# A change to a kernel

A Trainium2 kernel in Tile. Each change is traced through the code before it is run; then its result is given, and at the end why.

## The inputs

From the reference program:

~~~python
D_MODEL = 1024
BATCH = 1
SEQ = 1024
DEPTH = 1
DEC_BATCH = 1
DEC_SEQ = 64
PAST_LEN = 512
CHUNK = 64
Q_BLOCK = 128
GLA_HEADS = 4
GLA_DK = D_MODEL // 2 // GLA_HEADS
GLA_DV = D_MODEL // GLA_HEADS
GLA_QK = GLA_HEADS * GLA_DK
GLA_V = GLA_HEADS * GLA_DV
GLA_GATE_RANK = 16
GLA_GATE_TEMP = 16.0
SB_HEADS = 8
SB_DH = D_MODEL // SB_HEADS
SB_W = SB_HEADS * SB_DH
D_FF = 2816
LN_EPS = 1e-5
DN_ALPHA = (2 * DEPTH) ** 0.25
DN_BETA = (8 * DEPTH) ** -0.25
SPLITS = (GLA_QK, GLA_QK, GLA_V, GLA_V, GLA_GATE_RANK, SB_W, SB_W, SB_W, D_MODEL, D_MODEL)
D_IN = sum(SPLITS)
SPLIT_POINTS = tuple(int(v) for v in np.cumsum(SPLITS)[:-1])
kernel_name = 'gla_stickbreaking_macaron_deepnorm_stream'
_drawn_inputs = setup_inputs
def setup_inputs(seed: int = 0) -> dict:
    key = jax.random.key(seed)
    ks = iter(jax.random.split(key, 32))
    def nrm(shape, scale):
        return jax.random.normal(next(ks), shape, jnp.float32) * scale
    L = DEPTH
    return {
        'x_prompt': nrm((BATCH, SEQ, D_MODEL), 1.0),
        'x_sample': nrm((DEC_BATCH, DEC_SEQ, D_MODEL), 1.0),
        'state_gla': nrm((L, DEC_BATCH, GLA_HEADS, GLA_DK, GLA_DV), 1.0),
        'cache_sb_k': nrm((L, DEC_BATCH, PAST_LEN, SB_HEADS, SB_DH), 1.0),
        'cache_sb_v': nrm((L, DEC_BATCH, PAST_LEN, SB_HEADS, SB_DH), 1.0),
        'ffn1_w_in': nrm((L, D_MODEL, 2 * D_FF), D_MODEL ** -0.5),
        'ffn1_w_out': nrm((L, D_FF, D_MODEL), D_FF ** -0.5 * DN_BETA),
        'ln1_g': 1.0 + nrm((L, D_MODEL), 0.02),
        'ln1_b': nrm((L, D_MODEL), 0.02),
        'w_in': nrm((L, D_MODEL, D_IN), D_MODEL ** -0.5),
        'w_gla_gate_up': nrm((L, GLA_GATE_RANK, GLA_QK), GLA_GATE_RANK ** -0.5),
        'b_gla_gate': nrm((L, GLA_QK), 0.1),
        'g_gla_norm': 1.0 + nrm((L, GLA_HEADS, GLA_DV), 0.02),
        'w_gla_o': nrm((L, GLA_V, D_MODEL), GLA_V ** -0.5),
        'w_sb_o': nrm((L, SB_W, D_MODEL), SB_W ** -0.5),
        'w_out': nrm((L, D_MODEL, D_MODEL), D_MODEL ** -0.5 * DN_BETA),
        'ln2_g': 1.0 + nrm((L, D_MODEL), 0.02),
        'ln2_b': nrm((L, D_MODEL), 0.02),
        'ffn2_w_in': nrm((L, D_MODEL, 2 * D_FF), D_MODEL ** -0.5),
        'ffn2_w_out': nrm((L, D_FF, D_MODEL), D_FF ** -0.5 * DN_BETA),
        'ln3_g': 1.0 + nrm((L, D_MODEL), 0.02),
        'ln3_b': nrm((L, D_MODEL), 0.02),
    }
def setup_inputs(seed=0):
    import zlib
    import numpy as np
    out = dict(_drawn_inputs(seed))
    spreads = {}
    factors = {'cache_sb_k': 98.4,
     'g_gla_norm': 70.292,
     'ln2_g': 2.814,
     'ln2_b': 2.841,
     'ln3_g': 25.734,
     'ln3_b': 23.91,
     'cache_sb_v': 6.162}
    for name, (base, spread) in spreads.items():
        noise = np.random.default_rng([zlib.crc32(name.encode()), seed]).standard_normal(out[name].shape)
        drawn = base * np.exp(spread * noise) if base else spread * noise
        out[name] = __import__('jax').numpy.asarray(drawn.astype(out[name].dtype))
    for name, factor in factors.items():
        out[name] = (out[name] * factor).astype(out[name].dtype)
    return out
~~~

## The kernel

This version passes the check below. Parts that the changes do not touch are left out, as marked.

~~~python
from contextlib import ExitStack
from itertools import chain
import numpy as np
import concourse.bacc as bacc
import concourse.bass as bass
import concourse.tile as tile
from concourse import mybir
from concourse._compat import with_exitstack
from concourse.bass_utils import run_bass_kernel_spmd
from concourse.masks import make_identity
F32 = mybir.dt.float32
F32R = mybir.dt.float32r
# ... lines 13 to 16 left out
DRAM = bass.MemoryType.DRAM
P = 128
D = 1024
KT = D // P
TP = 1024
TS = 64
T = TP + TS
PAST = 512
DFF = 2816
NH = DFF // P
# ... lines 27 to 30 left out
HW = 272
NP = NH // 2
# ... lines 33 to 55 left out
def drain(gen, us=None):
    for got in gen:
        if us is not None:
            us -= got
            if us <= 0:
                return
# ... lines 62 to 78 left out
    y_out, k_out, v_out, gla_p, gla_s,
):
    nc = tc.nc
    cp = ctx.enter_context(tc.tile_pool(name="cp", bufs=1))
    dr = ctx.enter_context(tc.tile_pool(name="dr", bufs=1, space=DRAM))
    pst = ctx.enter_context(tc.tile_pool(name="pst", bufs=1, space=PSUM))
    def open_pool(name, **kw):
        pool = tc.tile_pool(name=name, bufs=1, reuse_waits="tile", **kw)
        return pool.__enter__(), lambda: pool.__exit__(None, None, None)
    d_h = dr.tile([D, T], F32, name="d_h")
    d_oa = dr.tile([D, T], F32, name="d_oa")
# ... lines 90 to 96 stand in the diff
    make_identity(nc, ident)
    ones = cp.tile([P, P], F32, name="ones")
    nc.gpsimd.memset(ones, 1.0 / D)
    eps = cp.tile([P, 1], F32, name="eps")
# ... lines 101 to 106 stand in the diff
        t = pool.tile([P, TW[0]], F32, name=tag, tag=tag, bufs=bufs[tag])
        return t[:, :w]
    def mmps():
        return pm.tile([P, 512], F32, name="mm", tag="mm", bufs=3)
    def stps():
        return pst.tile([P, 512], F32, name="st", tag="st")
    def vec(i):
        return vc[:, i : i + 1]
    NATT = 3
    def load_vectors():
        nc.sync.dma_start(out=vc, in_=vecs)
    def gla_constants():
        nc.sync.dma_start(out=wup[:16, :], in_=w_up)
        nc.sync.dma_start(out=wup[16:, :], in_=w_up)
        wlr = wp.tile([P, 1024], F32, name="raw", tag="raw", bufs=3)
        wlr = wlr[:, : KT * 16].rearrange("p (k m) -> p k m", m=16)
# ... lines 123 to 137 left out
    def wraw(src, r0, c0):
        raw = wp.tile([P, 1024], F32, name="raw", tag="raw", bufs=3)
        rv = raw.rearrange("p (k m) -> p k m", m=256)
        nc.sync.dma_start(
            out=rv,
            in_=src[r0 : r0 + 512, c0 : c0 + 256].rearrange("(k p) m -> p k m", p=P),
        )
        return rv
    def wslot():
        wh = wp.tile([P, 1024], F32R, name="wh", tag="wh", bufs=4)
        wl = wp.tile([P, 1024], F32R, name="wl", tag="wl", bufs=4)
        return wh, wl
    def wsplit(oh, ol, src):
        nc.scalar.copy(oh, src)
        nc.gpsimd.tensor_tensor(ol, src, f32(oh), op=ALU.subtract)
    def wpair(src, c0):
        raws = [wraw(src, 0, c0), wraw(src, 512, c0)]
        out = []
        for j in range(2):
            wh, wl = wslot()
            wh = wh.rearrange("p (k m) -> p k m", m=P)
            wl = wl.rearrange("p (k m) -> p k m", m=P)
            for h in range(2):
                ks = slice(4 * h, 4 * h + 4)
                wsplit(wh[:, ks, :], wl[:, ks, :], raws[h][:, :, j * P : (j + 1) * P])
            out.append((wh, wl))
        return out
    def wtile(src, c0):
        raw = wp.tile([P, 1024], F32, name="raw", tag="raw", bufs=3)
        rv = raw.rearrange("p (k m) -> p k m", m=P)
        nc.sync.dma_start(out=rv, in_=src[:, c0 : c0 + P].rearrange("(k p) m -> p k m", p=P))
        wh, wl = wslot()
        wh = wh.rearrange("p (k m) -> p k m", m=P)
        wl = wl.rearrange("p (k m) -> p k m", m=P)
        for ks in (slice(0, 4), slice(4, 8)):
            wsplit(wh[:, ks, :], wl[:, ks, :], rv[:, ks, :])
        return wh, wl
    def whalves(src, c0, r0s=(0, 512)):
        out = []
        for r0 in r0s:
            rv = wraw(src, r0, c0)
            wh, wl = wslot()
            wh = wh.rearrange("p (k m) -> p k m", m=256)
            wl = wl.rearrange("p (k m) -> p k m", m=256)
            wsplit(wh, wl, rv)
            out.append((wh, wl))
        return out
    def aslot(name, w):
        th = ap.tile([P, KT, 384], F32R, name=name + "h", tag=name + "h")
        tl = ap.tile([P, KT, 384], F32R, name=name + "l", tag=name + "l")
        return th[:, :, :w], tl[:, :, :w]
    def mm3(ps, wts, act, w):
        wh, wl = wts
        xh, xl = act
        for k in range(KT):
            nc.tensor.matmul(ps[:, :w], wh[:, k, :], xh[:, k, :], start=(k == 0), stop=False)
            nc.tensor.matmul(ps[:, :w], wh[:, k, :], xl[:, k, :], start=False, stop=False)
            nc.tensor.matmul(ps[:, :w], wl[:, k, :], xh[:, k, :], start=False, stop=(k == KT - 1))
    def layer_norm(w, acc, gi, bi, emit, waits):
# ... lines 197 to 203 stand in the diff
        for m in range(2, 5):
            nc.vector.tensor_add(s, s, acc[:, m, :])
        nc.gpsimd.tensor_tensor(sp, acc[:, 5, :], acc[:, 6, :], op=ALU.add)
        nc.gpsimd.tensor_tensor(sp, sp, acc[:, 7, :], op=ALU.add)
        nc.vector.tensor_add(s, s, sp)
        yield waits[0]
        mean = stat([s])
        parts = []
        for m in range(KT):
            nc.vector.tensor_tensor(acc[:, m, :], acc[:, m, :], mean, op=ALU.subtract)
            sq = tmp(w, "s" if m in (0, 5) else "sq")
            nc.scalar.activation(sq, acc[:, m, :], AF.Square)
            if m in (0, 5):
                parts.append(sq)
            elif m < 5:
                nc.vector.tensor_add(parts[0], parts[0], sq)
            else:
                nc.gpsimd.tensor_tensor(parts[1], parts[1], sq, op=ALU.add)
        yield waits[1]
        nc.vector.tensor_add(parts[0], parts[0], parts[1])
        var = stat(parts[:1])
# ... lines 225 to 227 left out
        for m in range(KT):
            nc.vector.scalar_tensor_tensor(
                acc[:, m, :], acc[:, m, :], vec(gi + m), rstd, op0=ALU.mult, op1=ALU.mult
            )
            nc.scalar.activation(acc[:, m, :], acc[:, m, :], AF.Identity, bias=vec(bi + m))
            emit(m)
    H = [None, None, None]
    def gate_tiles(c0, dst, pairs):
        wts = [wpair(w_in, c0 + pairs[0] * 256)]
        def run():
            for i, mp in enumerate(pairs):
                w2 = wts.pop() if i == 0 else wpair(w_in, c0 + mp * 256)
                for c, (t0, w) in reversed(list(enumerate(CHUNKS))):
                    for j in range(2):
                        m = 2 * mp + j
# ... lines 243 to 250 left out
    def token_major(c0, evac, cs=ALLC):
        hv = whalves(w_in, c0)
        for ti, (t0, n, c, i) in enumerate(TT):
            if c not in cs:
                continue
            ps = mmps()
            hh, hl = H[c]
            for k in range(KT):
                wh, wl = hv[k // 4]
                wh, wl = wh[:, k % 4, :], wl[:, k % 4, :]
                a, b = hh[:, k, i : i + n], hl[:, k, i : i + n]
                nc.tensor.matmul(ps[:n, :256], a, wh, start=(k == 0), stop=False)
                nc.tensor.matmul(ps[:n, :256], b, wh, start=False, stop=False)
                nc.tensor.matmul(ps[:n, :256], a, wl, start=False, stop=(k == KT - 1))
# ... lines 265 to 271 stand in the diff
        xa, xa_close = open_pool("xa")
        xb, xb_close = open_pool("xb")
        pq, pq_close = open_pool("pq", space=PSUM)
        p1, p1_close = open_pool("p1", side="right")
        if second:
# ... lines 277 to 283 stand in the diff
            nc.scalar.copy(wh, src)
            eng.tensor_tensor(wl, src, f32(wh), op=ALU.subtract)
            return wh, wl
        def in_forms(A):
            def add(a, b):
                t = ws.tile([P, 4, P], F32, name="sm", tag="sm", bufs=2)
                nc.vector.tensor_tensor(t, a, b, op=ALU.add)
                return t
            a11, a12, a21, a22 = A
            yield wform(a11, 4, nc.gpsimd)
            yield wform(a12, 4, nc.gpsimd)
            s1 = add(a21, a22)
            s2 = add(a11, s1)
            yield wform(s2, 4, nc.vector)
            yield wform(s1, 4, nc.vector)
            f7 = wform(add(a11, a21), 4, nc.vector)
            nc.vector.tensor_tensor(s2, s2, a12, op=ALU.add)
            yield f7
            yield wform(a22, 4, nc.gpsimd)
            yield wform(s2, 4, nc.vector)
        def behind(ins, other):
            tc.add_manual_dep(
                ins.ins,
                other.ins.name,
                mybir.DependencyInfo(mybir.DependencyClass.NoSync, mybir.DependencyReason.DATA),
                reason="order of issue",
            )
        def ahead(gen, n):
# ... lines 312 to 314 left out
            def pull():
                if not done[0]:
                    try:
                        q.append(next(gen))
                    except StopIteration:
                        done[0] = True
            for _ in range(n):
                pull()
            while q:
                yield q.popleft()
                pull()
# ... lines 326 to 332 stand in the diff
            return load_in(j, 0) + load_in(j, 1)
        def xc_tile(c, i, dtype=F32R):
            return ((xb, xa) if second else (xa, xb))[c].tile([P, 2, 4 * HW], dtype, name=f"xc{i}", tag=f"xc{i}")
        XC, raws = {0: {}, 1: {}}, {0: {}, 1: {}}
        for c in range(2):
            for i in range(NPROD):
                if i in (2, 3):
                    raws[c][i] = xc_tile(c, i, F32)
                else:
# ... lines 342 to 348 stand in the diff
            i, h = RAW[j, t]
            return raws[c][i][:, h, :]
        def split(hi, lo, src, eng):
            nc.scalar.copy(hi, src)
# ... lines 353 to 361 stand in the diff
            if i is None:
                hi, lo = b12[c]
            else:
                hi, lo = XC[c][i][:, 0, :], XC[c][i][:, 1, :]
            split(hi, lo, raw_x(c, j, t), eng)
        def combine_x(c, lo_eng):
            sub = ALU.subtract
            parts = []
            for k in range(2):
                ks = slice(k * 2 * HW, (k + 1) * 2 * HW)
                r11, r12, r21, r22 = (raw_x(c, j, t)[:, ks] for j in range(2) for t in range(2))
                tags = (("s1", 1), ("u2", 1), ("u3", 1), ("v", 1)) if k else (("g2", 1),) + (("ht", 3),) * 3
                n1, t3, t2, t4 = (
                    p1.tile([P, 2, HW], F32, name=t, tag=t, bufs=n).rearrange("p a b -> p (a b)") for t, n in tags
                )
                nc.vector.tensor_tensor(n1, r11, r12, op=sub)
                nc.vector.tensor_tensor(t3, r22, r12, op=sub)
                nc.vector.tensor_tensor(t2, r22, n1, op=ALU.add)
                nc.vector.tensor_tensor(t4, t2, r21, op=sub)
                parts.append((ks, n1, t3, t2, t4))
            for i in (2, 3):
                XC[c][i] = xc_tile(c, i)
            for ks, n1, t3, t2, t4 in parts:
                hi, lo = XC[c][2][:, 0, ks], XC[c][2][:, 1, ks]
                nc.scalar.mul(hi, t2, -1.0)
                nc.vector.scalar_tensor_tensor(lo, t2, -1.0, f32(hi), op0=ALU.mult, op1=sub)
                for i, t in ((3, n1), (4, t3), (5, t4)):
                    split(XC[c][i][:, 0, ks], XC[c][i][:, 1, ks], t, lo_eng)
        def ev(tag):
            return p1.tile([P, 2, HW], F32, name=tag, tag=tag)
# ... lines 392 to 398 stand in the diff
        def mm4(o, w, xh, xl, start, stop):
            kw = dict(skip_group_check=True)
            wh, wl = w
            for k in range(4):
# ... lines 403 to 428 stand in the diff
            b = None
            s1, u2, u3, g1, g2, v = (ev(n) for n in ("s1", "u2", "u3", "g1", "g2", "v"))
            for i in range(NPROD):
                w = next(forms)
                if i in (1, 3):
                    b = pq.tile([P, 2, 512], F32, name="qb", tag="qb", bufs=2)
                bank = a if i in (0, 2, 4, 5) else b
                for c in range(2):
                    t = XC[c][i]
                    mm4(bank[:, c, :HW], w, t[:, 0, :], t[:, 1, :], start=i in (0, 1, 3), stop=True)
                ps = bank[:, :, :HW]
                if i == 0:
                    nc.scalar.copy(s1, ps)
                elif i == 1:
                    nc.vector.tensor_tensor(g1, s1, ps, op=ALU.add)
                    nc.scalar.activation(g1, g1, AF.Silu)
                elif i == 2:
                    nc.scalar.copy(u2, ps)
                elif i == 4:
                    nc.scalar.copy(u3, ps)
                    nc.vector.tensor_tensor(v, u3, b[:, :, :HW], op=ALU.add)
                elif i == 5:
                    nc.vector.scalar_tensor_tensor(h[:, 0], g1, -0.5, ps, op0=ALU.mult, op1=ALU.mult)
                elif i == 6:
# ... lines 453 to 456 left out
        queued = []
        def hidden_forms(p):
            lo = hid.pop(2 * p)
            send = []
            def flush():
                while send:
                    i, st = send.pop()
                    d = nc.scalar.dma_start(out=d_f[i][:, :, p, :], in_=f32(st).rearrange("p (c e) -> p c e", c=2))
                    if queued:
                        behind(d, queued[-1])
# ... lines 467 to 473 stand in the diff
                    nc.vector.scalar_tensor_tensor(
                        v[:, :, 1, :], src, -1.0, f32(v[:, :, 0, :]), op0=ALU.mult, op1=ALU.subtract
                    )
                else:
                    nc.scalar.copy(v[:, :, 0, :], src)
                    nc.gpsimd.tensor_tensor(v[:, :, 1, :], src, f32(v[:, :, 0, :]), op=ALU.subtract)
                send.append((i, st))
            def two(a, b, op):
                t = p1.tile([P, 2, HW], F32, name="ht", tag="ht", bufs=3)
                nc.vector.tensor_tensor(t, a, b, op=op)
# ... lines 484 to 490 left out
            hi = hid.pop(2 * p + 1)
# ... lines 492 to 506 left out
        def a_tile(ij, mp, pool=None):
            name = "a%d%d%d" % (*ij, mp)
            A[ij, mp] = (pool or f2).tile([P, NP * P], F32, name=name, tag=name)
        def load_a(ij, mp, pool=None):
            if (ij, mp) not in A:
                a_tile(ij, mp, pool)
            r0 = ((2 * ij[0] + ij[1]) * 4 + mp) * P
            return tc.keep_in_program_order(nc.sync.dma_start(out=A[ij, mp], in_=w_u[r0 : r0 + P, :]))
        def load_block(ij):
            for mp in range(4):
                load_a(ij, mp)
        def load_hf(c, s, part):
            i = ORDER[c][s]
            if (c, s) not in hf:
                par = (7 * c + s) % 2
                hf[c, s] = f2.tile([P, NP, 2, HW], F32R, name=f"hf{par}", tag=f"hf{par}")
            t = hf[c, s].rearrange("p k h w -> p k (h w)")
            return tc.keep_in_program_order(
# ... lines 525 to 572 stand in the diff
        up = load_in(0, 1)
        forms = []
        forms.append(wform(gate[0], 4, nc.gpsimd))
        plain_x(0, 0, 0, nc.vector)
        forms.append(wform(gate[1], 4, nc.gpsimd))
        plain_x(0, 1, 0, nc.vector)
# ... lines 579 to 597 stand in the diff
            plain_gate_up(1, 0, forms)
# ... lines 599 to 618 stand in the diff
        f2, f2_close = open_pool("f2")
        pq, pq_close = open_pool("pq", space=PSUM)
        whole = slice(0, NP)
        for mp in (2, 3):
            load_a((0, 0), mp)
        for ij in ((0, 1), (1, 1)):
            for mp in range(4):
                a_tile(ij, mp)
# ... lines 627 to 633 stand in the diff
        def settle():
            drain(pend)
            p1_close()
            acp, acp_close = open_pool("acp", side="right")
            for c in (1, 0):
                acc[c] = acp.tile([P, KT, 2 * HW], F32, name=f"acc{c}", tag=f"acc{c}")
            lnp, lnp_close = open_pool("lnp", side="right")
            if not second:
# ... lines 642 to 649 stand in the diff
            fresh = [[True] * 4, [True] * 4]
            for c in range(2):
                seen = set()
                def onto(m, h, ps, op):
                    a = acc[c][:, m, h * HW : (h + 1) * HW]
                    if (m, h) not in seen:
                        seen.add((m, h))
                        nc.vector.scalar_tensor_tensor(a, a, ALPHA, ps, op0=ALU.mult, op1=op)
                    else:
                        nc.vector.tensor_tensor(a, a, ps, op=op)
                for s, i in enumerate(ORDER[c]):
                    if (c, s) != (0, 0) and (c, s) != (1, 6):
                        load_hf(*((c, s + 1) if s < 6 else (1, 0)), whole)
# ... lines 663 to 670 stand in the diff
                            if u < 8:
                                next(pend, None)
                            elif u == 8:
                                closers.extend(settle())
                        wh, wl = next(wforms)
                        if k0 == 0:
                            if on_a:
                                if banks[mp] is None:
                                    banks[mp] = pq.tile([P, 512], F32, name=f"a{mp}", tag=f"a{mp}")
                                bank = banks[mp]
                            else:
                                bank = pq.tile([P, 512], F32, name="b", tag="b", bufs=3)
                        if on_a:
                            bank = banks[mp]
                        o = bank[:, :HW]
                        acc_on = on_a and not new
                        for k in range(kn):
                            kk = k0 + k
                            kw = dict(skip_group_check=True)
                            xh, xl = t[:, kk, 0, :], t[:, kk, 1, :]
                            nc.tensor.matmul(o, wh[:, k, :], xh, start=(kk == 0 and not acc_on), stop=False, **kw)
                            nc.tensor.matmul(o, wh[:, k, :], xl, start=False, stop=False, **kw)
                            nc.tensor.matmul(o, wl[:, k, :], xh, start=False, stop=(kk == NP - 1), **kw)
                        if not second and (c, s) == (1, 6) and k0 + kn == NP and mp >= 2:
                            late.append((2 * mp + 1, o))
                        elif k0 + kn == NP:
                            m = 2 * mp
                            add, sub = ALU.add, ALU.subtract
                            if i == 0:
                                if c == 0:
                                    onto(m, 0, o, add)
                                else:
                                    onto(m, 1, o, add)
                                    onto(m + 1, 0, o, sub)
                                    onto(m + 1, 1, o, sub)
                            elif i == 1:
# ... lines 707 to 712 stand in the diff
                            elif i == 4:
                                onto(m + 1, 0, o, sub)
                                onto(m + 1, 1, o, sub)
                            elif i == 5:
                                onto(m + 1, 0, o, sub)
                            else:
                                onto(m, 1, o, add)
                        yield c, cost(3 * kn, HW)
        closers = []
        allouts = outs()
        first = []
        for c, us in allouts:
            if c == 1:
                first.append(us)
                break
        fill = chain(first, (us for _, us in allouts))
        return dict(
            ws=ws, pq=pq, pq_close=pq_close, f2_close=f2_close, pre_close=pre_close, ws_close=ws_close,
            acc=acc, late=late, fill=fill, closers=closers,
# ... lines 732 to 734 left out
    acc, late, fill = ff["acc"], ff["late"], ff["fill"]
    H = [None, None, None]
    X = [None, None, None]
    class View:
        def __init__(self, t0, w):
            self.c = t0 // (2 * HW)
            self.t0, self.w = t0 - self.c * 2 * HW, w
        def __getitem__(self, idx):
            _, m, _ = idx
            return acc[self.c][:, m, self.t0 : self.t0 + self.w]
    def norm1(t0, w, emit, waits):
        yield from layer_norm(w, View(t0, w), V_LN1G, V_LN1B, emit, waits)
        for m in range(0, KT, 4):
            nc.sync.dma_start(
                out=d_h[m * P : (m + 4) * P, t0 : t0 + w].rearrange("(k p) w -> p k w", p=P),
                in_=View(t0, w)[:, slice(m, m + 4), :],
            )
    def split1(t0, w, m, lo_eng):
# ... lines 753 to 755 left out
        src = View(t0, w)[:, m, :]
        nc.scalar.copy(oh, src)
        lo_eng.tensor_tensor(ol, src, f32(oh), op=ALU.subtract)
    nothing = lambda m: None
    weave(chain(norm1(0, HW, nothing, (30.0, 14.0)), norm1(HW, HW, nothing, (14.0, 14.0))), fill)
    drain(fill)
    acp_close, lnp_close, _ = ff["closers"]
# ... lines 763 to 772 left out
    wlr2 = mc.tile([P, KT, 32], F32R, name="wlr2")
# ... lines 774 to 781 left out
    for m in range(KT):
        split1(0, 384, m, nc.vector)
    for m, ps in late:
        a = acc[1][:, m, :HW]
        tc.keep_in_program_order(nc.vector.tensor_tensor(a, a, ps, op=ALU.subtract))
    for m in range(KT):
# ... lines 788 to 791 left out
    glr = gp0.tile([32, T], F32, name="glr")
    def low_rank(c):
        t0, w = CHUNKS[c]
        ps = mmps()
        hh, hl = H[c]
        for k in range(KT):
            nc.tensor.matmul(ps[:32, :w], wlr2[:, k, :], hh[:, k, :], start=(k == 0), stop=False)
            nc.tensor.matmul(ps[:16, :w], wlr2[:, k, :16], hl[:, k, :], start=False, stop=(k == KT - 1))
# ... lines 800 to 804 left out
        t0, w = CHUNKS[c]
        n64 = w // C64
        bg = vec(V_BG + hd)
        ps = mmps()
# ... lines 809 to 837 left out
    def gla_tiles(pool):
        return dict(
            qs=pool.tile([P, T], F32, name="qs", tag="qs"),
# ... lines 841 to 844 left out
            sg=gp0.tile([P, 2, T], F32, name="sg", tag="sg"),
# ... lines 846 to 860 left out
    def gla_qk(hd, g, cs):
# ... lines 862 to 864 left out
        for ci, c in enumerate(cs):
            t0, w = CHUNKS[c]
            ts = slice(t0, t0 + w)
            eb, enb, ed = gates
            n64, np = w // C64, w // P
            pr = slice(t0 // P, t0 // P + np)
            ev, od = slice(0, 2 * np, 2), slice(1, 2 * np, 2)
# ... lines 872 to 896 left out
            lead = slice(t0 // P, t0 // P + (n64 + 1) // 2)
# ... lines 898 to 931 left out
    drain(fill)
    low_rank(1)
    low_rank(2)
    drain(gla_v(0, g, (1, 2)))
    drain(gla_qk(0, g, (1, 2)))
    drain(gla_r(0, g, (1, 2)))
# ... lines 938 to 940 left out
    def gla_attend(hd, g, want):
# ... lines 942 to 975 left out
        def values(t, n, p, att, before, dst):
            for h in range(2):
                hs = slice(h * P, (h + 1) * P)
# ... lines 979 to 985 left out
        def norm(c, oc):
# ... lines 987 to 992 left out
            st = stps()
            nc.tensor.matmul(st[:, :w], ones, s0, start=True, stop=True)
            rstd = s1
            nc.scalar.activation(rstd, st[:, :w], AF.Sqrt, bias=eps, scale=float(D) / 256.0)
# ... lines 997 to 1006 left out
        pend = None
        cur = scores(*steps[0])
        yield want
        for si, (c, i) in enumerate(steps):
# ... lines 1011 to 1013 left out
            if pend is not None:
                next(pend, None)
                pend = None
# ... lines 1017 to 1019 left out
            if i + P >= CHUNKS[c][1]:
                pend = norm(c, oc)
                next(pend)
            yield want
        yield 2 * want
        next(pend, None)
    for hd in range(GH):
# ... lines 1027 to 1033 left out
        drain(fill)
# ... lines 1035 to 1044 left out
    def sb_tiles():
        k = tuple(sp.tile([P, T], F32R, name="k" + x, tag="k" + x, bufs=2) for x in "hl")
# ... lines 1047 to 1050 left out
        nc.vector.tensor_tensor(lo, ps, f32(hi), op=ALU.subtract)
# ... lines 1052 to 1054 left out
        for c, (t0, w) in enumerate(CHUNKS):
# ... lines 1056 to 1063 left out
        for c, (t0, w) in enumerate(CHUNKS):
# ... lines 1065 to 1069 left out
    def sb_v(pp, v):
# ... lines 1071 to 1073 left out
        cs = slice(pp * 256, (pp + 1) * 256)
        nc.sync.dma_start(out=v_out[:TP, cs].rearrange("(t p) m -> p t m", p=P), in_=v[:, :8, :])
        nc.sync.dma_start(out=v_out[TP:, cs], in_=v[:TS, 8, :])
    def sb_weights(L, n, q, k_of):
# ... lines 1078 to 1084 left out
        for n0, n1 in zip(cuts, cuts[1:]):
# ... lines 1086 to 1127 left out
    def sb_cache(pp):
        kc = wp.tile([P, 1024], F32, name="raw", tag="raw", bufs=3).rearrange("p (j n) -> p j n", n=PAST)
        vcache = sp.tile([P, 4, 256], F32, name="vcache", tag="vcache")
        cs = slice(pp * 256, (pp + 1) * 256)
# ... lines 1132 to 1134 left out
        for j in range(2):
# ... lines 1136 to 1138 left out
            kcTs.append((kh, kl))
        return kcTs, vcache
    def sb_attend(hd, k, q, v, cache, want):
        kcTs, vcache = cache
        j = hd % 2
        hs = slice(hd * P, (hd + 1) * P)
        js = slice(j * P, (j + 1) * P)
# ... lines 1146 to 1149 left out
        def v_new(b, m):
            return v[:, b, js]
        def v_cached(b, m):
            return vcache[:, b, js] if b < 4 else v[:m, 8, js]
        prev = None
        for t0, n, c, i in TT + [(None,) * 4]:
# ... lines 1156 to 1176 left out
    drain(sb_qk(0, qk))
    drain(sb_v(0, v))
    for hd in range(SBH):
# ... lines 1180 to 1183 left out
        if hd + 1 < SBH:
            nqk = sb_tiles()
            fills.append(sb_qk(hd + 1, nqk))
            total += 21.8
            if hd % 2 == 1:
                nv = sb_v_tile()
                fills.append(sb_v((hd + 1) // 2, nv))
                total += 23.6
        if hd in gates:
            fills.append(gate_tiles(*gates[hd]))
# ... lines 1194 to 1196 left out
        drain(fill)
# ... lines 1198 to 1203 left out
    acc = [None, None, None]
    for _ in range(4):
        bp.tile([P, 384], F32, name="g", tag="g", bufs=4)
    bp.tile([P, 640], F32, name="pad")
    bp.tile([P, KT, CHUNKS[2][1]], F32, name="acc2", tag="acc2")
    def acc_tile(c):
        pool = bp if c == 2 else ac2
        return pool.tile([P, KT, CHUNKS[c][1]], F32, name=f"acc{c}", tag=f"acc{c}")
    def slot_b(c):
        w = CHUNKS[c][1]
        th = bp.tile([P, KT, 384], F32R, name="Bh", tag="Bh")
        tl = bp.tile([P, KT, 384], F32R, name="Bl", tag="Bl")
# ... lines 1216 to 1218 left out
    def reload(c, src, dst):
        t0, w = CHUNKS[c]
        oh, ol = dst
        for k in range(0, KT, 2):
            raw = wp.tile([P, 1024], F32, name="raw", tag="raw", bufs=3)
            rv = raw[:, : 2 * w].rearrange("p (k w) -> p k w", w=w)
            nc.sync.dma_start(
                out=rv, in_=src[k * P : (k + 2) * P, t0 : t0 + w].rearrange("(k p) w -> p k w", p=P)
# ... lines 1227 to 1229 left out
    def product(wmat, act, cs, evac):
        for mp in range(KT // 2):
            wts = wpair(wmat, mp * 256)
            for i in range(2):
                for c in cs:
# ... lines 1235 to 1237 left out
                    evac(2 * mp + i, c, w, ps)
                    yield cost(24, w)
    def fetch(src, m, c):
        t0, w = CHUNKS[c]
        t = bp.tile([P, 384], F32, name="g", tag="g", bufs=4)[:, :w]
        nc.sync.dma_start(out=t, in_=src[m * P : (m + 1) * P, t0 : t0 + w])
        return t
    oa, ob, mg, ta = {}, {}, {}, {}
    def load_a(c, where):
        oa[c] = where(c)
        reload(c, d_oa, oa[c])
# ... lines 1249 to 1268 left out
        return product(w_bo, ob, cs, evac)
    def project_out(cs):
        for c in cs:
            acc[c] = acc_tile(c)
        def evac(m, c, w, ps):
            g = fetch(d_h, m, c)
            nc.vector.scalar_tensor_tensor(
                acc[c][:, m, :], g, ALPHA, ps[:, :w], op0=ALU.mult, op1=ALU.add
            )
        return product(w_o, mg, cs, evac)
# ... lines 1279 to 1289 stand in the diff
    part = branch_a((0, 1))
    drain(part, 20.0)
    load_b(0)
    drain(part, 15.0)
    load_b(1)
    drain(part)
    drain(branch_b((0, 1), {0: slot_b, 1: slot("X2")}))
    part = project_out((0, 1))
    drain(part, 30.0)
    load_a(2, slot("X0"))
    drain(part)
    part = branch_a((2,))
    drain(part, 6.0)
    load_b(2)
    weave(norm2(0), part)
    drain(part)
    part = branch_b((2,), {2: slot_b})
# ... lines 1307 to 1312 stand in the diff
    ap_close()
    mc_close()
    tp_close()
    wp_close()
    pm_close()
    ff = feed_forward(d_h2, f2_in, f2_out, d_hd, True)
    acc, fill = ff["acc"], ff["fill"]
    acp_close, lnp_close, lnp = ff["closers"]
    gb = lnp.tile([P, 2 * D], F32, name="gb")
    for j in range(2):
        nc.sync.dma_start(out=gb[:, j * D : (j + 1) * D], in_=lnrows[j].partition_broadcast(P))
    gain, bias = gb[:, :D], gb[:, D:]
    def norm3(c):
        for i in range(0, 2 * HW, P):
            n = min(P, 2 * HW - i)
            y = ff["ws"].tile([P, 1024], F32, name="raw", tag="raw", bufs=3)
            st = lnp.tile([P, 2, 6], F32, name="bn", tag="bn", bufs=2)
            mv = lnp.tile([P, 2], F32, name="mv", tag="mv", bufs=2)
            rs = lnp.tile([P, 2], F32, name="rs", tag="rs", bufs=2)
            for h in range(2):
                hs = slice(h * 512, (h + 1) * 512)
                ps = stps() if c == 0 else ff["pq"].tile([P, 512], F32, name="b", tag="b", bufs=3)
                for m in range(4):
                    nc.tensor.transpose(
                        ps[:n, m * P : (m + 1) * P], acc[c][:, 4 * h + m, i : i + n], ident
                    )
                nc.vector.bn_stats(st[:n, h, :], ps[:n, :])
                nc.scalar.copy(y[:n, hs], ps[:n, :])
                yield 2.0
            nc.vector.bn_aggr(mv[:n, :], st[:n, :, :])
# ... lines 1343 to 1345 left out
            for h in range(2):
                hs = slice(h * 512, (h + 1) * 512)
# ... lines 1348 to 1353 left out
            t = c * 2 * HW + i
            nc.sync.dma_start(out=y_out[t : t + n, :], in_=y[:n, :])
            yield 8.0
    drain(fill, 20.0)
    weave(norm3(0), fill)
    drain(fill)
    drain(norm3(1))
# ... lines 1361 to 1371 left out
):
    rows = [ln1_g, ln1_b, ln2_g, ln2_b, ln3_g, ln3_b, b_gla_gate, g_gla_norm]
    ins = {
        "x": np.concatenate([np.asarray(x_prompt)[0], np.asarray(x_sample)[0]], axis=0).T,
        "state": np.asarray(state_gla)[0, 0],
        "cache_k": np.asarray(cache_sb_k)[0, 0].reshape(PAST, D).T,
        "cache_v": np.asarray(cache_sb_v)[0, 0].reshape(PAST, D),
        "vecs": np.concatenate([np.asarray(r).reshape(-1, P) for r in rows], axis=0).T,
        "lnrows": np.concatenate([np.asarray(ln3_g), np.asarray(ln3_b)], axis=0),
        "f1_in": np.asarray(ffn1_w_in)[0]
        .reshape(KT, P, 2, NH, P).transpose(3, 2, 1, 0, 4).reshape(NH * 2 * P, D),
        "f1_out": np.asarray(ffn1_w_out)[0]
        .reshape(NP, 2, P, 4, 2, P).transpose(4, 1, 3, 2, 0, 5).reshape(16 * P, NP * P),
# ... lines 1385 to 1390 left out
        .reshape(KT, P, 2, NH, P).transpose(3, 2, 1, 0, 4).reshape(NH * 2 * P, D),
        "f2_out": np.asarray(ffn2_w_out)[0]
        .reshape(NP, 2, P, 4, 2, P).transpose(4, 1, 3, 2, 0, 5).reshape(16 * P, NP * P),
    }
    outs = {
        "y": (T, D),
        "k_new": (D, T),
        "v_new": (T, D),
# ... lines 1399 to 1402 left out
    aps = [nc.dram_tensor(n, a.shape, F32, kind="ExternalInput").ap() for n, a in ins.items()]
# ... lines 1404 to 1406 left out
    res = run_bass_kernel_spmd(
        nc, [{n: np.ascontiguousarray(a) for n, a in ins.items()}], core_ids=[0]
    ).results[0]
    y, kn, vn = res["y"], res["k_new"].T, res["v_new"]
    hs = (8, 128)
    return (
        y[:TP].reshape(1, TP, D),
        y[TP:].reshape(1, TS, D),
# ... lines 1415 to 1421 left out
~~~

## The check

Each version is built for the chip and then run in the instruction-level simulator with its race detector on. The run must end, and the outputs must be finite and agree with the reference within bounds. A version can fail by a data race, a semaphore race, a deadlock, NaN or inf, wrong values, a read of memory that it has not written, or a refusal by the build. The simulator fills memory that was never written with NaN and refuses most reads of bytes that still belong to an earlier tile. Tile gives a tile its slot at its first write; tiles of one tag take their slots in the order in which the code first writes them, while other ready work may be reordered; a deadlock over slots is found when the kernel is built.

## Change 1, to the kernel above

~~~diff
--- before.py
+++ after.py
@@ -90,7 +90,7 @@
     d_ob = dr.tile([D, T], F32, name="d_ob")
     d_ga = dr.tile([D, T], F32, name="d_ga")
     d_gb = dr.tile([D, T], F32, name="d_gb")
-    d_h2 = dr.tile([D, T], F32, name="d_h2")
+    d_h2 = [dr.tile([D, 2 * HW], F32, name=f"d_h2{c}") for c in range(2)]
     d_hd = [dr.tile([P, 2, NP, 2 * HW], F32, name=f"d_hd{i}") for i in range(7)]
     d_hc = [dr.tile([P, 2, NP, 2 * HW], F32, name=f"d_hc{i}") for i in range(7)]
     ident = cp.tile([P, P], F32, name="ident")
@@ -101,6 +101,7 @@
     nc.gpsimd.memset(eps, EPS)
     vc = cp.tile([P, NV], F32, name="vc")
     temps = [None, None]
+    sums = []
     TW = [384]
     def tmp(w, tag):
         pool, bufs = temps
@@ -197,7 +198,9 @@
         def stat(parts):
             ps = stps()
             for i, t in enumerate(parts):
-                nc.tensor.matmul(ps[:, :w], ones, t, start=(i == 0), stop=(i == len(parts) - 1))
+                sums.append(
+                    nc.tensor.matmul(ps[:, :w], ones, t, start=(i == 0), stop=(i == len(parts) - 1))
+                )
             return ps[:, :w]
         s, sp = tmp(w, "s"), tmp(w, "s")
         nc.vector.tensor_add(s, acc[:, 0, :], acc[:, 1, :])
@@ -265,7 +268,7 @@
             evac(ti, n, ps)
             yield cost(24, 256)
     NPROD = 7
-    ORDER = {0: (0, 1, 5, 3, 2, 4, 6), 1: (2, 3, 4, 6, 0, 1, 5)}
+    ORDER = {0: (0, 1, 4, 3, 5, 2, 6), 1: (2, 3, 4, 6, 0, 1, 5)}
     def feed_forward(src, w_i, w_u, d_f, second):
         ws, ws_close = open_pool("ws")
         pre, pre_close = open_pool("pre")
@@ -277,7 +280,9 @@
             for tag in ("ht", "s1", "u2", "u3", "v", "g2", "g1"):
                 for _ in range(3 if tag == "ht" else 1):
                     p1.tile([P, 2, HW], F32, name=tag, tag=tag, bufs=3 if tag == "ht" else 1)
-            p1.tile([P, 4 * HW], F32, name="hd", tag="hd", bufs=3)
+            for tag, n in (("st", 3), ("hd", 4)):
+                for _ in range(n):
+                    p1.tile([P, 4 * HW], F32, name=tag, tag=tag, bufs=n)
         def wform(src, n, eng):
             wh = ws.tile([P, 4, P], F32R, name="wh", tag="wh", bufs=6)[:, :n, :]
             wl = ws.tile([P, 4, P], F32R, name="wl", tag="wl", bufs=6)[:, :n, :]
@@ -326,7 +331,7 @@
         def load_in(j, g):
             raw = ws.tile([P, 1024], F32, name="raw", tag="raw", bufs=3)
             r0 = (2 * j + g) * P
-            nc.sync.dma_start(out=raw, in_=w_i[r0 : r0 + P, :])
+            tc.keep_in_program_order(nc.sync.dma_start(out=raw, in_=w_i[r0 : r0 + P, :]))
             v = raw.rearrange("p (k m) -> p k m", m=P)
             return [v[:, :4], v[:, 4:]]
         def load_gate_up(j):
@@ -342,7 +347,7 @@
                     XC[c][i] = xc_tile(c, i)
         RAW = {(0, 0): (2, 0), (0, 1): (3, 0), (1, 1): (2, 1), (1, 0): (3, 1)}
         b12 = {
-            c: [p1.tile([P, 4 * HW], F32R, name="b12", tag=tag, bufs=3) for tag in tags]
+            c: [p1.tile([P, 4 * HW], F32R, name="b12", tag=tag, bufs=3 + (second and tag == "hd")) for tag in tags]
             for c, tags in enumerate((("st", "st"), ("st", "hd")))
         }
         def raw_x(c, j, t):
@@ -353,9 +358,12 @@
             eng.tensor_tensor(lo, src, f32(hi), op=ALU.subtract)
         def load_x(c, j, t):
             t0 = (2 * c + t) * HW
-            nc.sync.dma_start(
-                out=raw_x(c, j, t).rearrange("p (k w) -> p k w", w=HW),
-                in_=src[j * 512 : (j + 1) * 512, t0 : t0 + HW].rearrange("(k p) w -> p k w", p=P),
+            s, t0 = (src[c], t * HW) if second else (src, t0)
+            tc.keep_in_program_order(
+                nc.sync.dma_start(
+                    out=raw_x(c, j, t).rearrange("p (k w) -> p k w", w=HW),
+                    in_=s[j * 512 : (j + 1) * 512, t0 : t0 + HW].rearrange("(k p) w -> p k w", p=P),
+                )
             )
         def plain_x(c, j, t, eng):
             i = {(0, 0): 0, (1, 0): 1, (1, 1): 6}.get((j, t))
@@ -392,7 +400,7 @@
         hid = {}
         def hidden(j):
             if j not in hid:
-                hid[j] = p1.tile([P, 4 * HW], F32, name="hd", tag="hd", bufs=3).rearrange(
+                hid[j] = p1.tile([P, 4 * HW], F32, name="hd", tag="hd", bufs=3 + second).rearrange(
                     "p (t c w) -> p t c w", t=2, c=2
                 )
             return hid[j]
@@ -403,26 +411,29 @@
                 s = slice(k * HW, (k + 1) * HW)
                 nc.tensor.matmul(o, wh[:, k, :], xh[:, s], start=(start and k == 0), stop=False, **kw)
                 nc.tensor.matmul(o, wh[:, k, :], xl[:, s], start=False, stop=False, **kw)
-                nc.tensor.matmul(o, wl[:, k, :], xh[:, s], start=False, stop=(stop and k == 3), **kw)
+                last = nc.tensor.matmul(o, wl[:, k, :], xh[:, s], start=False, stop=(stop and k == 3), **kw)
+            return last
         def plain_gate_up(j, c, forms):
             h = hidden(j)
             def xs(jj, t):
                 i = {(0, 0): 0, (1, 0): 1, (1, 1): 6}.get((jj, t))
                 return b12[c] if i is None else (XC[c][i][:, 0, :], XC[c][i][:, 1, :])
-            banks = []
+            banks, marks = [], []
             for g in range(2):
                 bank = pq.tile([P, 2, 512], F32, name="qb", tag="qb", bufs=2)
                 banks.append(bank)
                 w = forms[2 * g : 2 * g + 2]
                 for t in range(2):
                     for jj in range(2):
-                        mm4(bank[:, t, :HW], w[jj], *xs(jj, t), start=(jj == 0), stop=(jj == 1))
+                        mark = mm4(bank[:, t, :HW], w[jj], *xs(jj, t), start=(jj == 0), stop=(jj == 1))
+                marks.append(mark)
                 if g == 0:
                     g1 = ev("g1")
                     nc.scalar.activation(g1, bank[:, :, :HW], AF.Silu)
             nc.vector.scalar_tensor_tensor(
                 h[:, :, c, :], g1, 0.5, banks[1][:, :, :HW], op0=ALU.mult, op1=ALU.mult
             )
+            return marks
         def gate_up(j, forms):
             h = hidden(j)
             a = pq.tile([P, 2, 512], F32, name="qa", tag="qa")
@@ -467,7 +478,7 @@
             def out(i, src, neg=False):
                 flush()
                 tag = "hd" if p == NP - 1 and i == 4 else "st"
-                st = p1.tile([P, 4 * HW], F32R, name="st", tag=tag, bufs=3)
+                st = p1.tile([P, 4 * HW], F32R, name="st", tag=tag, bufs=3 + (second and tag == "hd"))
                 v = st.rearrange("p (c h w) -> p c h w", c=2, h=2)
                 if neg:
                     nc.scalar.mul(v[:, :, 0, :], src, -1.0)
@@ -525,48 +536,37 @@
                 nc.sync.dma_start(out=f32(t[:, part, :]), in_=d_f[i][:, c, part, :])
             )
         def load_acc(c):
+            s, t0 = (src[c], 0) if second else (src, c * 2 * HW)
             for m in range(0, KT, 2):
                 nc.sync.dma_start(
                     out=acc[c][:, m : m + 2, :],
-                    in_=src[m * P : (m + 2) * P, c * 2 * HW : (c + 1) * 2 * HW].rearrange("(k p) w -> p k w", p=P),
+                    in_=s[m * P : (m + 2) * P, t0 : t0 + 2 * HW].rearrange("(k p) w -> p k w", p=P),
                 )
-        FROM = {0: (0, 0), 1: (0, 1), 2: (0, 0), 3: (1, 1), 4: (1, 0), 5: (1, 1), 6: (0, 1)}
+        FROM = {0: (0, 0), 1: (0, 1), 2: (1, 1), 3: (1, 0), 4: (0, 0), 5: (1, 1), 6: (0, 1)}
         def units(c, s):
             if (c, s) == (0, 0):
                 return [(mp, kh) for kh in KH for mp in range(4)]
             return [(mp, kh) for mp in range(4) for kh in KH]
         def out_forms():
             n = 0
-            lag = []
             for c in range(2):
                 for s, i in enumerate(ORDER[c]):
                     if c == 0 and s == 2:
-                        load_block((1, 0))
-                    if c == 1 and s in (2, 3, 4):
-                        load_block({2: (0, 0), 3: (1, 1), 4: (0, 1)}[s])
+                        load_block((1, 1))
+                    if c == 1 and s in (1, 3, 4):
+                        load_block({1: (1, 1), 3: (0, 0), 4: (0, 1)}[s])
                     for mp, (k0, kn) in units(c, s):
                         def blk(ij, mp=mp, k0=k0, kn=kn):
                             return A[ij, mp][:, k0 * P : (k0 + kn) * P].rearrange("p (k m) -> p k m", m=P)
                         def plus(a, b, blk=blk):
                             nc.vector.tensor_tensor(blk(a), blk(a), blk(b), op=ALU.add)
-                        if c == 0 and i == 2:
-                            plus((0, 0), (1, 1))
-                        if c == 0 and i == 3 and lag:
-                            lag.pop(0)((1, 1), (1, 0))
-                            if lag:
-                                lag.pop(0)((1, 1), (1, 0))
+                        if c == 0 and i in (3, 4, 6):
+                            plus(*{4: ((0, 0), (1, 0)), 3: ((1, 0), (1, 1)), 6: ((0, 1), (1, 1))}[i])
                         n += 1
-                        on_dve = n % 5 == 1 or (n % 5 == 3 and not (c == 0 and i in (2, 3)))
+                        on_dve = n % 5 == 1 or (n % 5 == 3 and not (c == 0 and i in (3, 4, 5, 6)))
                         yield wform(blk(FROM[i]), kn, nc.vector if on_dve else nc.gpsimd)
-                        if c == 0:
-                            if i == 5:
-                                lag.append(plus)
-                                if len(lag) > 6:
-                                    lag.pop(0)((1, 1), (1, 0))
-                            elif i == 3:
-                                plus((1, 0), (0, 0))
-                            elif i == 4:
-                                plus((0, 1), (0, 0))
+                        if c == 0 and i == 5:
+                            plus((1, 1), (0, 0))
         gate = load_in(0, 0)
         for jt in ((0, 0), (1, 0), (0, 1), (1, 1)):
             load_x(0, *jt)
@@ -579,19 +579,23 @@
         plain_x(0, 0, 1, nc.vector)
         plain_x(0, 1, 1, nc.vector)
         forms += [wform(t, 4, nc.gpsimd) for t in up]
-        plain_gate_up(0, 0, forms)
+        marks = plain_gate_up(0, 0, forms)
         if second:
-            forms = [wform(t, 4, nc.gpsimd) for t in load_gate_up(1)]
-            plain_gate_up(1, 0, forms)
+            for j in (1, 2):
+                forms = [wform(t, 4, nc.gpsimd) for t in load_gate_up(j)]
+                marks += plain_gate_up(j, 0, forms)
+            for ins, mark in ():
+                behind(ins, mark)
         for jt in ((0, 0), (1, 0), (0, 1), (1, 1)):
             load_x(1, *jt)
         for jt in ((0, 0), (1, 0), (0, 1), (1, 1)):
             plain_x(1, *jt, nc.vector)
         if second:
             combine_x(0, nc.gpsimd)
-            plain_gate_up(1, 1, forms)
-            forms = [wform(t, 4, nc.gpsimd) for t in load_gate_up(0)]
-            plain_gate_up(0, 1, forms)
+            plain_gate_up(2, 1, forms)
+            for j in range(2):
+                forms = [wform(t, 4, nc.gpsimd) for t in load_gate_up(j)]
+                plain_gate_up(j, 1, forms)
         else:
             plain_gate_up(0, 1, forms)
             forms = [wform(t, 4, nc.gpsimd) for t in load_gate_up(1)]
@@ -599,20 +603,23 @@
             combine_x(0, nc.vector)
             plain_gate_up(1, 1, forms)
         combine_x(1, nc.gpsimd)
-        js = range(2, NH)
+        js = range(3 if second else 2, NH)
         forms = ahead((f for j in js for f in in_forms(load_gate_up(j))), 4)
         pend = hidden_forms(0)
         for j in js:
-            if j % 2:
+            if j % 2 and j > 3 - (not second):
                 pend = hidden_forms(j // 2)
             if j == NH - 2:
                 for mp in range(2):
                     load_a((0, 0), mp, pre)
             for step, _ in enumerate(gate_up(j, forms)):
-                if j % 2 == 0 or step in (2, 4):
+                if j % 2 == 0 or step in (2, 4) or (second and j == 3):
                     next(pend, None)
             if j % 2 == 0:
                 drain(pend)
+            elif second and j == 3:
+                drain(pend)
+                pend = hidden_forms(1)
         xb_close()
         xa_close()
         pq_close()
@@ -627,7 +634,10 @@
         a_tile((1, 0), 0)
         load_hf(0, 0, whole)
         load_block((0, 1))
-        queued.append(load_hf(0, 1, slice(0, NP - 1)))
+        load_hf(0, 1, slice(0, NP - 1))
+        for mp in range(3):
+            last = load_a((1, 0), mp)
+        queued.append(last)
         wforms = ahead(out_forms(), 4)
         acc = [None, None]
         late = []
@@ -642,8 +652,8 @@
                 temps[:] = lnp, {"s": 3, "sq": 2, "r": 1}
                 TW[0] = HW
             load_hf(0, 1, slice(NP - 1, NP))
+            load_a((1, 0), 3, lnp if second else None)
             load_acc(0)
-            load_block((1, 1))
             return acp_close, lnp_close, lnp
         def outs():
             banks = [None] * 4
@@ -663,8 +673,8 @@
                     t = hf[c, s]
                     if c == 0 and s == 3:
                         load_acc(1)
-                    on_a = i in (0, 2, 4) or (c == 1 and i == 1)
-                    new = i not in (2, 4, 1) if c == 0 else i not in (4, 1)
+                    on_a = i in (0, 2) or (c == 1 and i in (1, 4))
+                    new = i != 2 if c == 0 else i not in (4, 1)
                     bank = None
                     for u, (mp, (k0, kn)) in enumerate(units(c, s)):
                         if (c, s) == (0, 0):
@@ -707,6 +717,9 @@
                                 onto(m, 0, o, add)
                             elif i == 2:
                                 onto(m, 1, o, add)
+                                if c == 0:
+                                    onto(m + 1, 0, o, sub)
+                                    onto(m + 1, 1, o, sub)
                             elif i == 3:
                                 onto(m, 1, o, add)
                                 onto(m + 1, 1, o, sub)
@@ -1279,11 +1292,15 @@
     def norm2(c):
         t0, w = CHUNKS[c]
         yield from layer_norm(w, acc[c], V_LN2G, V_LN2B, lambda m: None, WAITS[3 + c])
-        for m in range(0, KT, 4):
-            nc.sync.dma_start(
-                out=d_h2[m * P : (m + 4) * P, t0 : t0 + w].rearrange("(k p) w -> p k w", p=P),
-                in_=acc[c][:, m : m + 4, :],
-            )
+        for h in range(2):
+            a, b = max(t0, h * 2 * HW), min(t0 + w, (h + 1) * 2 * HW)
+            for m in range(0, KT, 4) if a < b else ():
+                nc.sync.dma_start(
+                    out=d_h2[h][m * P : (m + 4) * P, a - h * 2 * HW : b - h * 2 * HW].rearrange(
+                        "(k p) w -> p k w", p=P
+                    ),
+                    in_=acc[c][:, m : m + 4, a - t0 : b - t0],
+                )
     load_a(0, slot_b)
     drain(bridge)
     load_a(1, slot("X2"))
@@ -1307,6 +1324,7 @@
     weave(norm2(1), part)
     drain(part)
     drain(project_out((2,)))
+    sums.clear()
     drain(norm2(2))
     bp_close()
     ac2_close()
~~~

### Trace

1. Hunks in order.
 - `d_h2` becomes two DRAM tiles [1024, 544].
 - `sums` is a list that collects the `stat` matmuls.
 - `ORDER[0]` becomes (0,1,4,3,5,2,6).
 - Placeholders in `p1` when `second`: `st` 3, `hd` 4.
 - `load_in` and `load_x` are wrapped in `keep_in_program_order`; `load_x` indexes `src[c]` when `second`.
 - `bufs` of tag `hd` is 4 when `second`, in `b12`, `hidden` and `out`.
 - `mm4` returns its last matmul; `plain_gate_up` returns `marks`.
 - `load_acc` reads `src[c]`; `FROM`, the block loads and the `plus` calls change.
 - Plain products cover j = 0, 1, 2 when `second`, followed by a loop over `()`; `js` and `pend` change to match.
 - A(1,0) blocks 0 to 2 load early, and block 3 in `settle`, from `lnp` when `second`. The A(1,1) load moves from `settle` to s == 2.
 - `on_a` and `new` change; i == 2 gains two `onto` calls.
 - `norm2` stores in two halves; `sums.clear()`.

2. Are the halves of `d_h2` written completely? The acc slots are 384 wide, and taking 1088 columns as 384, 384, 320 gives: chunk 0 a=0, b=384 in half 0, and a=544 > b=384 in half 1, skipped. Chunk 1 gives 384..544 in half 0 and 544..768 in half 1, at columns 0..224. Chunk 2 is skipped in half 0 and gives 224..544 in half 1. Both tiles are covered. Reads: `s, t0 = (src[c], t * HW)` stays in 0..544, and `load_acc` reads 0..544. In the first call `src` is a plain tensor and the old offsets remain. Closed by `a - h * 2 * HW : b - h * 2 * HW`.

3. Are the weight sums right? The old code made, for i = 0..6: A00; A01; A00+A10+A11; A10+A11; A00+A10; A11; A01+A00+A10+A11.
 New c = 0: i=0 A00, i=1 A01. At i=4 `plus((0,0),(1,0))` gives A00+A10, read from (0,0). At i=3 (1,0) becomes A10+A11, read there. i=5 reads (1,1) = A11, and only after its yield adds (0,0), giving A11+A00+A10. i=2 reads that. i=6 adds it to A01. All seven agree. `units` gives each (mp, kh) once, so each piece is added once.

4. c = 1, order 2,3,4,6,0,1,5: i=2 reads (1,1), then s == 1 reloads it with A11. i=3 reads (1,0) and i=4 reads (0,0), both still sums. s == 3 reloads (0,0) after i=4, and i=6 reads (0,1) in that step. s == 4 reloads (0,1). Then i=0, 1, 5 read plain A00, A01, A11. No reload precedes the last use of the sum it overwrites.

5. Is each A block loaded before its `plus`? (1,0) blocks 0..2 load before `out_forms` starts. Block 3 loads in `settle`, called at u == 8 of product (0,0). `wform` holds at most four k tiles, so 11 tiles need at least three parts per mp, hence at least 12 units per product. At u == 8 the generator, four ahead, is at about unit 12, far from s = 2. (1,1) loads at s == 2 before its first use at i=3. Closed.

6. Output banks. Formerly for c = 0 the `a` banks held P0, P0+P2, P0+P2+P4, and the last was subtracted from both halves of m+1. Now i=4 goes to a `b` bank, so P4 alone is subtracted; i=2 accumulates on P0 (`new = i != 2`), and the bank P0+P2 is added to (m,1) and, by the new lines, subtracted from both halves of m+1. The total is unchanged. Either i=4 or another product may be first on (m+1, ·): `onto` multiplies by ALPHA on first sight whichever comes first. For c = 1 `on_a` is {0,2,1,4} as before.

7. Can the pending P0 lose its written bits before i=2, which starts without clearing? Four `a` banks, three `b` and one `st` make eight, one bank each. The Trainium skill's PSUM page says a first matmul clears the bits of its own 2 KiB bank only; the `b` matmuls of i=1,4,3,5 touch other banks. The vector reads of the `a` bank change no bits. Closed.

8. Slots of `hd` when `second`: first writes in code order are h0, h1, h2 (plain, c = 0), then the `hd` member of `b12[1]`. That is four of four. All three h tiles stay live for c = 1. h3 needs the slot of `b12[1]`, whose last reader is `plain_gate_up(1, 1, forms)`, earlier in the code. At j = 3 `hidden_forms(0)` runs through and is drained, releasing h0 and h1 for h4 and h5. At j = 4 `hidden_forms(1)` is drained (h2, h3). At j = 5 a new one starts, p = 2; the last is j = 21, p = 10. For the first call `j > 2` starts p = 1 at j = 3 as before. No tile waits on a later user.

9. Is every (j, c) pair formed? `second`: c = 0 for 0, 1, 2; c = 1 for 2 with the kept forms, then 0 and 1 reloaded. `wh` has six slots and four forms are held; `combine_x` uses none. The kept forms are those of j = 2, matching `plain_gate_up(2, 1, forms)`. Closed.

10. The loop `for ins, mark in (): behind(ins, mark)` runs zero times, so `sums` orders nothing. Does anything need that order? `behind` adds a NoSync edge, an order of issue. The data path from norm2's stats through its stores to `load_x(1, …)` is a tile dependence on `d_h2[1]`, and the one `st` bank is tracked as well. Without the edges the code order stays a valid order. Only time is lost.

11. Can the kept program order cause a cycle? The order is that of the code: load_in(0), load_x(0), load_in(0..2), load_x(1). load_x(1) waits for norm2(2), emitted earlier and needing none of these loads. The flush DMA behind `queued[-1]`, the (1,0) block 2 load, waits for `f2` memory, released by the products in `xa`/`xb`, not by `p1`. In `settle` the last `load_hf` precedes block 3, which waits for `p1` memory already drained by `drain(pend)`. No loop.

12. Space. An A tile is 5632 B, an `hf` 23936 B. `f2` in the second call: 13 A tiles plus two `hf` = 121088 B; in the first, 14 give 126720. `p1`: nine of 2176 plus seven of 4352 = 50048 second, 45696 first. With `ws` 40960 and `pre` 11264: first call 224640 (as in the passing version); second 223360; second with `xa`/`xb`, 121856, gives 224128. Neither second figure exceeds the first. Right side after `p1`: `acp` 34816 + A 5632 + `gb` 8192 + about 256 = 48896, below 50048. Closed, as far as printed tiles show.

13. Weighed: no step left a fault. The riskiest new access is i=2 accumulating on P0 four products later, closed by `new = i != 2` with separate banks and the added `onto` lines. Second is the four-slot `hd` rotation, closed by `bufs=3 + second` and the drain at j == 3. Forecast: the version passes, with the emptied loop costing time only.

Verdict before the run: it passes the check (chance of passing: 88 in 100).

### Result

The version passed the check.

## Why change 1 passed

A near version deadlocked:

~~~text
DeadlockException: Deadlock detected!
  line 1423, in kernel: with tile.TileContext(nc) as tc:
~~~

From that version to this one:

~~~diff
--- before.py
+++ after.py
@@ -585,5 +585,5 @@
                 forms = [wform(t, 4, nc.gpsimd) for t in load_gate_up(j)]
                 marks += plain_gate_up(j, 0, forms)
-            for ins, mark in zip(sums[:1], (marks[0],)):
+            for ins, mark in ():
                 behind(ins, mark)
         for jt in ((0, 0), (1, 0), (0, 1), (1, 1)):
~~~

The order of issue between norm2's tail and the next feed-forward is where the near version broke. `sums.clear()` precedes `drain(norm2(2))`, so `sums[0]` is the mean matmul of `norm2(2)`. `marks[0]` is the last matmul of the first bank in `plain_gate_up(0, 0, forms)`, which the code writes later.

The near version looped over `zip(sums[:1], (marks[0],))`. By the name `behind` and its use with `queued`, this issues the earlier mean matmul after the later product. The near version differs only in that line, and its build reported "Deadlock detected!". The added edge therefore closes a cycle.

The message names no pair. Of `d_h2`, `marks[0]` needs only `d_h2[0]`, which `norm2(2)` does not write; its other inputs are weights. The return path therefore lies outside `d_h2`'s data: `load_in(0, 0)`, whose weights `marks[0]` needs, is kept in program order behind `norm2(2)`'s stores on `nc.sync`, and those need its mean. Slots or memory may add another path: the feed-forward's pools open after `bp_close()` and the other closes, and bytes held by tiles of `norm2(2)` cannot go free before its mean is issued. The pool addresses are not printed.

`for ins, mark in ():` adds no edge, so `norm2(2)` can finish first and this loop makes nothing wait on later code. The deciding rule comes from the code and the message: an edge from earlier to later code must not meet a wait the other way.

The other risks hold: A(1,1) is summed only after its own use, and P0+P2 stays in its own bank.

On a chip. No chip run of this version is shown, and a pass in the simulator leaves that open.

The trace in hindsight. The forecast was right. Step 10 decided it: the loop over `()` adds no edge, so code order stays valid.

Step 13 is false in "four products later": in `(0, 1, 4, 3, 5, 2, 6)` product 2 comes five after product 0, with four between. The bank argument stands.

"Costing time only" in step 13, like "Only time is lost" in step 10, has no support: the one run with that loop filled deadlocked. Whether any other edge there would save time is not run.

Step 2 rested on chunk widths, and steps 3 and 5 on `KH` covering all 11 tiles, both left out. Its "acc slots are 384 wide" is not printed: `acc_tile` takes its width from `CHUNKS[c][1]`, and the printed 384 belongs to other tiles. The pass settles for the checker that the halves of `d_h2`, the four `hd` slots and the space hold; it does not show whether any bytes took part in the near version's cycle.

To carry over. When a manual order edge makes an instruction wait for one written later in the code, check whether the later one needs slots or bytes that are released only after the earlier one, even where no data passes between them.
